# A change to a kernel

A Trainium2 kernel in Tile. Each change is traced through the code before it is run; then its result is given, and at the end why.

## The inputs

From the reference program:

~~~python
D_MODEL = 1024
BATCH = 1
SEQ = 1024
DEPTH = 1
D_FF = 2816
SSM_WIDTH = 512
SSM_GROUP = 16
SSM_GROUPS = SSM_WIDTH // SSM_GROUP
SSM_STATE = 64
DT_MIN = 1e-3
DT_MAX = 1e-1
ATT_HEADS = 8
ATT_HEAD_DIM = 64
ATT_WIDTH = ATT_HEADS * ATT_HEAD_DIM
GRID_W = 64
WIN_H = 8
WIN_W = 16
IN_COLS = SSM_WIDTH + 3 * ATT_WIDTH + 2 * D_MODEL
SPLITS = (SSM_WIDTH,
          SSM_WIDTH + ATT_WIDTH,
          SSM_WIDTH + 2 * ATT_WIDTH,
          SSM_WIDTH + 3 * ATT_WIDTH,
          SSM_WIDTH + 3 * ATT_WIDTH + D_MODEL)
EPS = 1e-6
NEG_INF = -1e30
kernel_name = "hybrid_s5_natten_macaron_encoder"
~~~

The reference program's inputs, by name, type and shape:

~~~text
x: float32 [1, 1024, 1024]
ffn1_norm: float32 [1, 1024]
ffn1_w_gate: float32 [1, 1024, 2816]
ffn1_w_up: float32 [1, 1024, 2816]
ffn1_w_down: float32 [1, 2816, 1024]
mix_norm: float32 [1, 1024]
w_in: float32 [1, 1024, 4096]
ssm_a_re_fwd: float32 [1, 32, 64]
ssm_a_im_fwd: float32 [1, 32, 64]
ssm_log_dt_fwd: float32 [1, 32]
ssm_b_re_fwd: float32 [1, 32, 64, 16]
ssm_b_im_fwd: float32 [1, 32, 64, 16]
ssm_c_re_fwd: float32 [1, 32, 16, 64]
ssm_c_im_fwd: float32 [1, 32, 16, 64]
ssm_a_re_bwd: float32 [1, 32, 64]
ssm_a_im_bwd: float32 [1, 32, 64]
ssm_log_dt_bwd: float32 [1, 32]
ssm_b_re_bwd: float32 [1, 32, 64, 16]
ssm_b_im_bwd: float32 [1, 32, 64, 16]
ssm_c_re_bwd: float32 [1, 32, 16, 64]
ssm_c_im_bwd: float32 [1, 32, 16, 64]
ssm_d: float32 [1, 512]
ssm_w_glu: float32 [1, 512, 512]
ssm_b_glu: float32 [1, 512]
att_rpb: float32 [1, 8, 15, 31]
w_branch_ssm: float32 [1, 512, 1024]
w_branch_att: float32 [1, 512, 1024]
w_out: float32 [1, 1024, 1024]
ffn2_norm: float32 [1, 1024]
ffn2_w_gate: float32 [1, 1024, 2816]
ffn2_w_up: float32 [1, 1024, 2816]
ffn2_w_down: float32 [1, 2816, 1024]
final_norm: float32 [1024]
~~~

## The kernel

This version passes the check below. Parts that the changes do not touch are left out, as marked.

~~~python
import itertools
import math
import concourse.bass as bass
import concourse.tile as tile
from concourse import mybir
F32 = mybir.dt.float32
F32R = mybir.dt.float32r
I32 = mybir.dt.int32
AF = mybir.ActivationFunctionType
ALU = mybir.AluOpType
PSUM = bass.MemoryType.PSUM
DRAM = bass.MemoryType.DRAM
P = 128
KD = 8
NT = 1024
HALF = 512
NF = 22
BLOCKS = [1, 3, 3, 3, 3, 3, 3, 3]
EPS = 1e-6
BIG = 1e30
G1, GM, G2, GF, DS, BG = 0, 8, 16, 24, 32, 36
NVEC = 40
NG = 32
NB = 16
RL = 240
PACE = 6
LAG = 4
FILL = (24, 3, 3)
FETCH = 36
GELU = (12, 8)
LEAD = (40,110)
def hs(half):
    return slice(half * HALF, half * HALF + HALF)
class Weights:
    def __init__(self, nc, pool):
        self.nc, self.pool = nc, pool
        self.units, self.loaded, self.split, self.at = [], 0, 0, 0
        self.raw, self.parts = {}, {}
    def plan(self, src):
        self.units.append(src)
    def load(self, upto):
        while self.loaded < min(upto, len(self.units)):
            src = self.units[self.loaded]
            n = src.shape[1]
            raw = self.pool.tile([P, 1024], F32, tag="wr", name="wr", bufs=3)
            self.nc.sync.dma_start(out=raw[:, :n], in_=src)
            self.raw[self.loaded] = (raw, n)
            self.loaded += 1
    def _split(self, upto):
        nc = self.nc
        while self.split < min(upto, len(self.units)):
            self.load(self.split + 1)
            raw, n = self.raw.pop(self.split)
            hi = self.pool.tile([P, 1024], F32R, tag="wh", name="wh", bufs=4)
            lo = self.pool.tile([P, 1024], F32R, tag="wl", name="wl", bufs=4)
            nc.scalar.copy(hi[:, :n], raw[:, :n])
            nc.vector.tensor_tensor(out=lo[:, :n], in0=raw[:, :n], in1=hi[:, :n].bitcast(F32), op=ALU.subtract)
            self.parts[self.split] = (hi, lo)
            self.split += 1
            self.load(self.split + 3)
    def next(self, ahead=2):
        self._split(self.at + 1 + ahead)
        got = self.parts.pop(self.at)
        self.at += 1
        return got
class Body:
    def __init__(self, nc, tc, a, out, dbg=None):
        self.nc, self.tc, self.a, self.out, self.dbg = nc, tc, a, out, dbg or {}
    def mm(self, out, lhsT, rhs, start=True, stop=True):
        self.nc.tensor.matmul(out, lhsT, rhs, start=start, stop=stop)
    def bank(self, name="ps"):
        return self.psum.tile([P, HALF], F32, tag="ps", name=name, bufs=8)
    def pair(self, dt, name, pool=None, tag="b"):
        pool = pool or self.big
        return [pool.tile([P, HALF], dt, tag=tag, name=f"{name}{i}") for i in (0, 1)]
    def square_add(self, st, h, eng=None):
        nc = self.nc
        if "acc" not in st:
            st["acc"] = self.const.tile([P, HALF], F32, tag="acc", name="acc", bufs=2)
            nc.scalar.activation(out=st["acc"], in_=h, func=AF.Square)
        else:
            sq = self.const.tile([P, HALF], F32, tag="sq", name="sq", bufs=2)
            nc.scalar.activation(out=sq, in_=h, func=AF.Square)
            (eng or nc.gpsimd).tensor_tensor(out=st["acc"], in0=st["acc"], in1=sq, op=ALU.add)
    def rsqrt(self, y, ps, t, m):
        nc = self.nc
        nc.scalar.activation(out=t, in_=ps, func=AF.Sqrt, bias=self.eps[:, 0:1])
        nc.vector.tensor_scalar(out=m, in0=ps, scalar1=EPS, scalar2=None, op0=ALU.add)
        nc.vector.reciprocal(y, t)
        nc.vector.tensor_tensor(out=t, in0=y, in1=y, op=ALU.mult)
        nc.vector.scalar_tensor_tensor(out=t, in0=t, scalar=-0.5, in1=m, op0=ALU.mult, op1=ALU.mult)
        nc.vector.scalar_tensor_tensor(out=y, in0=t, scalar=1.5, in1=y, op0=ALU.add, op1=ALU.mult)
    def rstd(self, st, half, then=None):
        nc = self.nc
        ps = self.bank()
        for t in range(4):
            self.mm(ps[:, 2 * t : 2 * t + 2], st["acc"][:, t * P : t * P + P], self.ones[:, 0:2])
        new = lambda n: self.const.tile([P, 8], F32, tag=n, name=n, bufs=2)
        y = self.rt[half] = new("rt")
        self.rsqrt(y, ps[:, 0:8], new("rtt"), new("rtm"))
        diag = self.const.tile([P, HALF], F32, tag="sq", name="diag", bufs=2)
# ... lines 102 to 106 left out
        def spread():
            ps = self.bank()
            self.mm(ps, self.ones, diag)
            self.rs[half] = self.const.tile([P, HALF], F32, tag="rs", name="rs", bufs=2)
            nc.scalar.copy(self.rs[half], ps)
            if then:
                then()
        self.defer(1, spread)
    def enter(self, h, k, half, gcol, u, pool, tag):
        nc = self.nc
        n = 16 if tag == "act" else None
        hi = pool.tile([P, HALF], F32R, tag=tag, name="uh", bufs=n)
        lo = pool.tile([P, HALF], F32R, tag=tag, name="ul", bufs=n)
        g = self.vecs[:, gcol + k : gcol + k + 1]
        nc.scalar.activation(out=hi, in_=h[k][half], func=AF.Copy, scale=g)
        nc.vector.scalar_tensor_tensor(
            out=lo, in0=h[k][half], scalar=g, in1=hi.bitcast(F32), op0=ALU.mult, op1=ALU.subtract
        )
        u[0][k][half], u[1][k][half] = hi, lo
    def new_u(self):
        return [[None, None] for _ in range(KD)], [[None, None] for _ in range(KD)]
    def defer(self, n, fn):
        self.later.append([n, fn])
    def poke(self):
        for item in list(self.later):
            item[0] -= 1
            if item[0] <= 0:
                self.later.remove(item)
                item[1]()
    def split(self, hi, lo, x):
        self.nc.scalar.copy(hi, x)
        self.nc.vector.tensor_tensor(out=lo, in0=x, in1=hi.bitcast(F32), op=ALU.subtract)
    def normed(self, h, gcol, u, place):
        sts = [{}, {}]
        def parts(d, half):
            self.enter(h, d, half, gcol, u, *place[half])
        def done(d, half):
            if half == 0 and d:
                parts(d - 1, 0)
            self.square_add(sts[half], h[d][half])
            if d == KD - 1:
                if half == 0:
                    parts(d, 0)
                else:
                    for k in range(KD):
                        parts(k, 1)
                self.defer(2, lambda: self.rstd(sts[half], half))
        done.sts = sts
        return done
    def passes(self, banks, w, cols, xh, xl, ks, halves=(0, 1), first=True, last=True):
        wh, wl = w
        n = len(ks)
        for part, xs in ((wh, (xh, xl)), (wl, (xh,))):
            for i, k in enumerate(ks):
                for j, x in enumerate(xs):
                    for half in halves:
                        st = first and part is wh and i == 0 and j == 0
                        sp = last and part is wl and i == n - 1
                        self.mm(banks[half], part[:, cols(i)], x[k][half], st, sp)
                        yield
    def run(self, gen):
        for _ in gen:
            pass
# ... lines 170 to 182 left out
    def ffn(self, h, uh, ul, done, side, fresh=False):
        nc, W = self.nc, self.W
        tile_f = {}
        col = lambda i: slice(i * P, i * P + P)
        def evac(f, gate, up, half):
            sg = self.tmp.tile([P, HALF], F32, tag="t1", name="sg", bufs=2)
            a = self.tmp.tile([P, HALF], F32, tag="t2", name="a", bufs=2)
            nc.vector.tensor_tensor(out=sg, in0=gate, in1=self.rs[half], op=ALU.mult)
            nc.scalar.activation(out=sg, in_=sg, func=AF.Silu)
            nc.vector.tensor_tensor(out=a, in0=up, in1=self.rs[half], op=ALU.mult)
            nc.vector.tensor_tensor(out=a, in0=a, in1=sg, op=ALU.mult)
            self.split(tile_f[f][0][half], tile_f[f][1][half], a)
        held, ended = [], []
        def settle():
            while held:
                evac(*held.pop(0))
        def gate_up(f):
            tile_f[f] = (self.pair(F32R, "ah"), self.pair(F32R, "al"))
            wg = W.next()
            wu = W.next() if f == 0 and fresh else None
            for halves in ((0,), (1,)) if f < 1 + fresh else ((0, 1),):
                g = {half: self.bank() for half in halves}
                u = None
                if wu and halves == (0,):
                    u = {0: self.bank()}
                    for k in range(KD):
                        for banks, w in ((g, wg), (u, wu)):
                            self.run(self.passes(banks, w, lambda i: col(k), uh, ul, [k], halves, k == 0, k == KD - 1))
                else:
                    self.run(self.passes(g, wg, col, uh, ul, range(KD), halves))
                self.poke()
                if f == 1 and halves == (1,):
                    settle()
                wu = wu or W.next()
                if not u:
                    u = {half: self.bank() for half in halves}
                    self.run(self.passes(u, wu, col, uh, ul, range(KD), halves))
                self.poke()
                held.extend((f, g[half], u[half], half) for half in halves)
            if f == 0 and not fresh:
                while self.later:
                    self.poke()
            if f or not fresh:
                settle()
            side()
        def down(f0, n, halves, final):
            xh = [tile_f[f0 + i][0] for i in range(n)]
            xl = [tile_f[f0 + i][1] for i in range(n)]
            for dp in range(4):
                w = W.next()
                while ended:
                    done(*ended.pop(0))
                for d in (0, 1):
                    banks = {half: self.bank() for half in halves}
                    c = lambda i: slice(i * 256 + d * P, i * 256 + d * P + P)
                    self.run(self.passes(banks, w, c, xh, xl, range(n), halves))
                    for half in halves:
                        t = h[2 * dp + d][half]
                        nc.vector.scalar_tensor_tensor(
                            out=t, in0=banks[half], scalar=0.5, in1=t, op0=ALU.mult, op1=ALU.add
                        )
                        if final:
                            ended.append((2 * dp + d, half))
                self.poke()
                side()
        f0, prev = 0, None
        for n in BLOCKS:
            for i in range(n):
                gate_up(f0 + i)
                if i == 0 and prev:
                    down(*prev, (0, 1), False)
            prev = (f0, n)
            f0 += n
        down(*prev, (0,), True)
        down(*prev, (1,), True)
        while ended:
            done(*ended.pop(0))
    def ssm_params(self, pool, keep):
        nc = self.nc
        raw = pool.tile([P, 3, NG], F32, name="sraw")
        nc.sync.dma_start(out=raw, in_=self.a["ssm_p"])
        are, aim, ldt = raw[:, 0, :], raw[:, 1, :], raw[:, 2, :]
        count = [0]
        def new():
            count[0] += 1
            return pool.tile([P, NG], F32, tag="sp", name=f"sp{count[0]}", bufs=14)
        def tt(x, y, op, out=None):
            out = new() if out is None else out
            nc.vector.tensor_tensor(out=out, in0=x, in1=y, op=op)
            return out
        def ts(x, s1, op0, s2=None, op1=None, out=None):
            out = new() if out is None else out
            if op1 is None:
                nc.vector.tensor_scalar(out=out, in0=x, scalar1=s1, scalar2=None, op0=op0)
            else:
                nc.vector.tensor_scalar(out=out, in0=x, scalar1=s1, scalar2=s2, op0=op0, op1=op1)
            return out
        def stt(x, s, y, op0, op1, out=None):
            out = new() if out is None else out
            nc.vector.scalar_tensor_tensor(out=out, in0=x, scalar=s, in1=y, op0=op0, op1=op1)
            return out
        MAGIC = 12582912.0
        def nearest(x, scale):
            n = ts(x, scale, ALU.mult, MAGIC, ALU.add)
            return ts(n, MAGIC, ALU.subtract, out=n)
        def exp(x):
# ... lines 289 to 300 left out
            e = pool.tile([P, NG], I32, tag="se", name="se", bufs=1)
# ... lines 302 to 343 left out
        L = pool.tile([P, 2, 9, NG], F32, name="lpow")
        def cmul(o, x, y, n):
            t = pool.tile([P, 4, NG], F32, tag="sc", name="sc", bufs=2)
            u = pool.tile([P, 4, NG], F32, tag="sc", name="sc", bufs=2)
            t, u = t[:, :n], u[:, :n]
            tt(x[0], y[0], ALU.mult, out=t)
            tt(x[1], y[1], ALU.mult, out=u)
            tt(t, u, ALU.subtract, out=o[0])
            tt(x[0], y[1], ALU.mult, out=t)
            tt(x[1], y[0], ALU.mult, out=u)
            tt(t, u, ALU.add, out=o[1])
        def lam(k, n=1):
            return (L[:, 0, k : k + n, :], L[:, 1, k : k + n, :])
        def wide(k, n):
            return tuple(x.to_broadcast([P, n, NG]) for x in lam(k))
# ... lines 359 to 371 left out
        self.f = keep.tile([P, 2, NG], F32, name="sf")
# ... lines 373 to 375 left out
        tt(ni, are, ALU.mult, out=u)
# ... lines 377 to 380 left out
        self.rho = keep.tile([P, NG], F32, name="rho")
# ... lines 382 to 384 left out
        self.rot = keep.tile([P, 7, 2, NG], F32, name="rot")
# ... lines 386 to 392 left out
        self.PW = keep.tile([P, 2, 8, NG], F32, name="pw")
        self.PO = keep.tile([P, 2, 8, NG], F32, name="po")
# ... lines 395 to 400 left out
    def ssm_k0(self, q):
        nc, pool = self.nc, self.ssm
        gs = slice(8 * q, 8 * q + 8)
        bc = pool.tile([P, 8, 64], F32, name="k0bc", bufs=1)
        nc.sync.dma_start(out=bc, in_=self.a["ssm_bc"][:, gs, :])
        yield
        bb = pool.tile([P, 4, P], F32, name="k0bb", bufs=1)
        t = pool.tile([P, P], F32, tag="lt", name="k0t", bufs=1)
# ... lines 409 to 415 left out
        ps = self.bank()[:, :P]
        self.mm(ps, bb[:, 0], bb[:, 2], True, False)
        self.mm(ps, bb[:, 1], bb[:, 3], False, True)
        o = pool.tile([P, P], F32, name="k0o", bufs=1)
# ... lines 420 to 426 left out
    def bbar(self, ore, oim, bc, gs, t, eng):
        n = bc.shape[1]
        fr = self.f[:, 0, gs].unsqueeze(2).to_broadcast([P, n, 16])
        fi = self.f[:, 1, gs].unsqueeze(2).to_broadcast([P, n, 16])
        br, bi = bc[:, :, 0:16], bc[:, :, 16:32]
        m = lambda o, x, y, op: eng.tensor_tensor(out=o, in0=x, in1=y, op=op)
        m(ore, br, fr, ALU.mult)
        m(t, bi, fi, ALU.mult)
        m(ore, ore, t, ALU.subtract)
        m(oim, bi, fr, ALU.mult)
        m(t, br, fi, ALU.mult)
        m(oim, oim, t, ALU.add)
    def load_bc(self, b):
        self.bc = self.ssm.tile([P, 2, 64], F32, tag="bc", name="bc", bufs=2)
        self.nc.sync.dma_start(out=self.bc, in_=self.a["ssm_bc"][:, 2 * b : 2 * b + 2, :])
    def ssm_prep(self, b):
# ... lines 443 to 447 left out
        pad = pool.tile([P, 2, 2, 2, 16], F32, tag="pad", name="pad", bufs=1)
        bb = pool.tile([P, 2, 2, 16], F32, tag="bb", name="bb", bufs=1)
        t = pool.tile([P, 2, 16], F32, tag="bt", name="bt", bufs=1)
# ... lines 451 to 456 left out
        nci = pool.tile([P, 2, 16], F32, tag="nci", name="nci", bufs=1)
# ... lines 458 to 461 left out
        le = pool.tile([P, 2, 2, 8, 16], F32, tag="le", name="le", bufs=1)
        lo = pool.tile([P, 2, 2, 8, 16], F32, tag="lo", name="lo", bufs=4)
# ... lines 464 to 468 left out
        ):
            t = pool.tile([P, 2, 8, 16], F32, tag=tag, name=tag, bufs=1)
# ... lines 471 to 478 left out
    def ssm_table(self, b):
        nc, pool, st = self.nc, self.ssm, self.ss[b]
        m = lambda o, x, y, op: nc.vector.tensor_tensor(out=o, in0=x, in1=y, op=op)
        if b % 2 == 0:
            tab = self.tab = pool.tile([P, 2, 4, P], F32, tag="tab", name="tab", bufs=1)
# ... lines 484 to 486 left out
            for i in range(7):
# ... lines 488 to 490 left out
                y = pool.tile([P, 2, 4, 64], F32, tag="tb", name="ty", bufs=1)[:, :, :, 0:n]
# ... lines 492 to 495 left out
                m(new[:, 1], new[:, 1], y[:, 0], ALU.add)
        st["tab"] = (self.tab, slice(2 * (b % 2), 2 * (b % 2) + 2))
    def ssm_operands(self, b):
        nc, pool, st = self.nc, self.ssm, self.ss[b]
        ps = self.bank()
        for c in (0, 1):
            for g in (0, 1):
                o = (2 * c + g) * P
                nc.tensor.transpose(ps[:, o : o + P], st["le"][:, c, g].rearrange("p s c -> p (s c)"), self.ident)
        let = pool.tile([P, 2, 2, P], F32, tag="let", name="let", bufs=2)
        nc.scalar.copy(let.rearrange("p a b c -> p (a b c)"), ps)
        st["let"] = let
        ps = self.bank()[0:32, 0 : 2 * P]
        for g in (0, 1):
            for c in (0, 1):
# ... lines 511 to 517 left out
        o = pool.tile([32, 2, P], F32, tag="ko", name="ko", bufs=1)
# ... lines 519 to 522 left out
    def ssm_loads(self, b):
        nc, pool, st = self.nc, self.ssm, self.ss[b]
        st["m"] = pool.tile([P, 2, P], F32, tag="mm", name="sm", bufs=3)
        st["u"] = pool.tile([P, 2, P], F32, tag="su", name="su", bufs=3)
        nc.sync.dma_start(out=st["u"], in_=self.zs[b])
        for g in (0, 1):
            src = bass.AP(
                tensor=self.rows.tensor, offset=self.rows.offset + (2 * b + g) * 16 * RL, ap=[[16, 8], [RL, 16], [1, P]]
            )
            nc.sync.dma_start(out=st["m"][:, g], in_=src)
    def ssm_enter(self, b):
        nc, pool, st = self.nc, self.ssm, self.ss[b]
        ps = self.bank().rearrange("p (c g j) -> p c g j", c=2, g=2)
        for c in (0, 1):
            for g in (0, 1):
                self.mm(ps[:, c, g], st["let"][:, c, g], st["u"][:, g])
        e = pool.tile([P, 2, 2, P], F32, tag="ev", name="ev", bufs=1)
        nc.scalar.copy(e[0:64], ps[0:64])
        nc.scalar.copy(e[64:128].rearrange("p c g j -> p (c g) j"), ps[64:128].rearrange("p c g j -> p (c g) j")[:, :, ::-1])
        st["e"] = e
    def rotate(self, x, st):
        nc, pool = self.nc, self.ssm
        tab, gs = st["tab"]
        c = tab[:, 0, gs, :].rearrange("p g j -> p (g j)")
        s = tab[:, 1, gs, :].rearrange("p g j -> p (g j)")
        ta = pool.tile([P, 2, 2 * P], F32, tag="ta", name="ta", bufs=1)
        tb = pool.tile([P, 2, 2 * P], F32, tag="tb", name="tb", bufs=1)
        xx = x.rearrange("p c g j -> p c (g j)")
        nc.vector.tensor_tensor(out=ta, in0=xx, in1=c.unsqueeze(1).to_broadcast([P, 2, 2 * P]), op=ALU.mult)
        nc.vector.tensor_tensor(out=tb, in0=xx, in1=s.unsqueeze(1).to_broadcast([P, 2, 2 * P]), op=ALU.mult)
        return ta, tb
    def ssm_scan(self, b):
        nc, pool, st = self.nc, self.ssm, self.ss[b]
        ta, tb = self.rotate(st["e"], st)
        yield
        w = pool.tile([P, 2, 2, P], F32, tag="ev", name="ww", bufs=1)
        f = lambda x: x.rearrange("p g j -> p (g j)")
# ... lines 560 to 567 left out
        ta, tb = self.rotate(w, st)
        yield
        s = self.sx
        f = lambda x: x.rearrange("p c (g j) -> p c g j", g=2)
# ... lines 572 to 579 left out
    def ssm_leave(self, b):
        nc, pool, st = self.nc, self.ssm, self.ss.pop(b)
        ps = self.bank()[:, 0 : 2 * P]
        for g in (0, 1):
            o = ps[:, g * P : g * P + P]
            self.mm(o, st["m"][:, g], st["u"][:, g], True, False)
            for c in (0, 1):
                self.mm(o, st["lo"][:, c, g].rearrange("p t c -> p (t c)"), st["s"][:, c, g], False, c == 1)
        y = pool.tile([P, 2, P], F32, tag="sy", name="sy", bufs=1)
        nc.scalar.copy(y.rearrange("p g j -> p (g j)"), ps)
# ... lines 590 to 592 left out
    def ssm_steps(self):
        self.sx = self.ssm.tile([P, 2, 2, P], F32, name="sx", bufs=1)
        self.nc.vector.memset(self.sx, 0.0)
        self.load_bc(0)
        k0 = [self.ssm_k0(q) for q in range(4)]
        next(k0[0])
        for n in range(NB + 4):
            if 0 <= n - 2 < NB:
                self.ssm_loads(n - 2)
            if 0 <= n - 3 < NB:
                self.ssm_enter(n - 3)
            yield
            scan = self.ssm_scan(n - 3) if 0 <= n - 3 < NB else iter(())
            next(scan, None)
            yield
            if 0 <= n - 4 < NB:
                self.ssm_leave(n - 4)
            yield
            next(scan, None)
            yield
            next(scan, None)
            if 0 <= n - 1 < NB:
                self.ssm_operands(n - 1)
            if n == 1 or (n % 4 == 0 and 0 < n < NB):
                next(k0[n // 4])
            yield
            if n < NB:
                self.ssm_prep(n)
            if n % 4 == 2 and n // 4 < 3:
                next(k0[n // 4 + 1])
            if n == 0 or (n % 4 == 3 and n // 4 < 3):
                next(k0[(n + 1) // 4])
            yield
            if 0 <= n - 2 < NB:
                self.ssm_table(n - 2)
            yield
    def plan_mix(self, W):
        a = self.a
# ... lines 631 to 634 left out
        for i in range(8):
            W.plan(a["w_v"][i % 4])
        for hp in range(4):
            W.plan(a["w_in"][4 + hp])
            W.plan(a["w_in"][8 + hp])
        for i in range(4):
            W.plan(a["w_glu"][i])
# ... lines 642 to 645 left out
    def ssm_inputs(self, u, pool, side):
        nc, W = self.nc, self.W
        col = lambda i: slice(i * P, i * P + P)
        view = lambda x: x.rearrange("p (c s r) -> p c s r", c=4, s=8)
        for c in range(4):
            w = W.next()
            z = pool.tile([P, NT], F32, tag="z", name="z", bufs=2)
            zv = z.rearrange("p (s r c) -> p c s r", s=8, r=16)
            waiting = []
            for halves in ((0,), (1,)) if c == 0 else ((0, 1),):
                banks = {half: self.bank() for half in halves}
                self.run(self.passes(banks, w, col, *u, range(KD), halves))
                self.poke()
                waiting += banks.items()
            while self.later:
                self.poke()
            for half, ps in waiting:
# ... lines 663 to 674 left out
    def gates(self, u):
        nc, W = self.nc, self.W
        for c in range(16):
            w = W.next()
            banks = [self.bank(), self.bank()]
            yield from self.passes(banks, w, lambda i: slice(i * P, i * P + P), *u, range(KD))
            for half in (0, 1):
                g = self.ssm.tile([P, HALF], F32, tag="g", name="g", bufs=2)
                nc.scalar.copy(g, banks[half])
                nc.sync.dma_start(out=self.gs[c, :, hs(half)], in_=g)
    def values(self, u, V):
        nc, W = self.nc, self.W
        for half in (0, 1):
            banks = [self.bank() for _ in range(4)]
            for q in range(4):
                wh, wl = W.next()
                for part, xs in ((wh, u), (wl, u[:1])):
                    for i in (0, 1):
                        k = 2 * q + i
                        for j, x in enumerate(xs):
                            for t in range(4):
                                self.mm(
                                    banks[t], x[k][half][:, t * P : t * P + P], part[:, i * HALF : i * HALF + HALF],
                                    k == 0 and j == 0 and part is wh, k == KD - 1 and part is wl,
                                )
                                yield
            for t in range(4):
                v = self.big.tile([P, HALF], F32, tag="b", name="V")
                nc.scalar.activation(out=v, in_=banks[t], func=AF.Copy, scale=self.rt[half][:, 2 * t : 2 * t + 1])
                V.append(v)
    def heads(self, u):
        nc, W = self.nc, self.W
        box = {}
        def queries_keys(hp, own, stage):
            got = []
            for which in (0, 1):
                w = W.next()
                banks = [self.bank(), self.bank()]
                if hp == 3 and which:
                    for k in range(KD):
                        yield from self.passes(
                            banks, w, lambda i: slice(k * P, k * P + P), *u, [k], (0, 1), k == 0, k == KD - 1
                        )
                else:
                    yield from self.passes(banks, w, lambda i: slice(i * P, i * P + P), *u, range(KD))
                place = (self.big, "b", None) if own else (self.mix, "qk", 8)
                hi, lo = ([place[0].tile([P, HALF], F32R, tag=place[1], name="qk", bufs=place[2]) for _ in (0, 1)] for _ in (0, 1))
                scale = 1.0 if which else -0.125
                for half in (0, 1):
                    t = stage.tile([P, HALF], F32, tag="st", name="qt", bufs=4)
                    nc.vector.tensor_tensor(out=t, in0=banks[half], in1=self.rs[half], op=ALU.mult)
                    nc.scalar.activation(out=hi[half], in_=t, func=AF.Copy, scale=scale)
                    nc.vector.scalar_tensor_tensor(
                        out=lo[half], in0=t, scalar=scale, in1=hi[half].bitcast(F32), op0=ALU.mult, op1=ALU.subtract
                    )
                got.append((hi, lo))
            box[hp] = got
        return queries_keys, box
    def attend(self, V, queries_keys, box, y, s, at):
        nc, pool = self.nc, self.mix
        def fill(n=0):
            for _ in range(n):
                if next(filler, "end") == "end":
                    return
        bm = self.bm
        def window(c):
            return max(c - 1, 0), min(c + 1, 7)
        def scores(h, c):
            (qh, ql), (kh, kl) = box[h // 2]
            e = h % 2
            r = slice(64 * e, 64 * e + 64)
            lo, hi = window(c)
            ps = self.bank()
            q = slice((c % 4) * P, (c % 4) * P + P)
            runs = []
            for half in (0, 1):
                a, b = max(lo, 4 * half), min(hi, 4 * half + 3)
                if a <= b:
                    runs.append((half, a, b))
            for half, a, b in runs:
                o = ps[:, (a - lo) * P : (b - lo + 1) * P]
                kk = slice((a - 4 * half) * P, (b - 4 * half + 1) * P)
                for i, (x, y) in enumerate(((qh, kh), (ql, kh), (qh, kl))):
                    self.mm(o, x[c // 4][r, q], y[half][r, kk], i == 0, i == 2)
            return ps
        def soften(h, c, ps):
            lo, hi = window(c)
            n = (hi - lo + 1) * P
            t = bm[h][0 if 0 < c < 7 else 1]
            f0 = P if c == 0 else 0
            s = pool.tile([P, 384], F32, tag="s", name="s", bufs=LAG + 2)
            sm = pool.tile([P, 4], F32, tag="sm", name="sm", bufs=LAG + 2)
            nc.vector.tensor_tensor_reduce(
                out=s[:, :n], in0=ps[:, :n], in1=t[:, f0 : f0 + n], scale=1.0, scalar=3.0e38,
                op0=ALU.add, op1=ALU.min, accum_out=sm[:, 0:1],
            )
            nc.scalar.activation(
                out=s[:, :n], in_=s[:, :n], func=AF.Exp, bias=sm[:, 0:1], scale=-1.0, accum_out=sm[:, 1:2]
            )
            return s, sm
        def normalise(c, got):
            s, sm = got
            lo, hi = window(c)
            n = (hi - lo + 1) * P
            nc.vector.reciprocal(sm[:, 2:3], sm[:, 1:2])
            nc.vector.tensor_scalar(out=s[:, :n], in0=s[:, :n], scalar1=sm[:, 2:3], scalar2=None, op0=ALU.mult)
            return s
        def turn(c, s):
            lo, hi = window(c)
            n = hi - lo + 1
            ps = self.bank()
            for i in range(n):
                nc.tensor.transpose(ps[:, i * P : i * P + P], s[:, i * P : i * P + P], self.ident)
            pt = pool.tile([P, 384], F32, tag="pt", name="pt", bufs=4)
            nc.scalar.copy(pt[:, : n * P], ps[:, : n * P])
            return pt
        out = {}
        def values(h, c, pt):
            lo, hi = window(c)
            r = slice(64 * (h % 2), 64 * (h % 2) + 64)
            half = c // 4
            if c % 4 == 0:
                out["ps"] = self.bank()
            o = out["ps"][r, (c % 4) * P : (c % 4) * P + P]
            d = slice(h * 64, h * 64 + 64)
            for i in range(lo, hi + 1):
                self.mm(o, V[i][:, d], pt[:, (i - lo) * P : (i - lo + 1) * P], i == lo, i == hi)
            if c % 4 == 3 and h < 6:
                t = pool.tile([P, HALF], F32, tag="yh", name="yh", bufs=2)
                nc.vector.tensor_copy(t[r], out["ps"][r])
                nc.sync.dma_start(out=self.ya[h // 2, r, hs(half)], in_=t[r])
            elif c % 4 == 3:
                for x in at:
                    if h == 6:
                        x[3][half] = self.big.tile([P, HALF], F32R, tag="b", name="at")
                self.split(at[0][3][half][r], at[1][3][half][r], out["ps"][r])
        items = [(h, c) for h in range(8) for c in range(8)]
        jobs = [(y, self.sd, i, half, 0.5) for i in range(4) for half in (0, 1)]
        jobs += [(at, self.ya, i, half, 1.0) for i in range(3) for half in (0, 1)]
        stage, loaded = {}, []
        end = len(items)
        held, ending = [], iter(())
        filler = itertools.chain(*(queries_keys(hp, hp % 2 == 0, pool) for hp in (1, 2, 3)), self.glu(y, held))
        for n in range(end + LAG + 2):
            if n % 8 == 4 and n // 8 + 1 < 8:
                self.bias(n // 8 + 1)
            fill(FILL[0] if n < 1 else 0)
            if n < end:
                stage[n] = soften(*items[n], scores(*items[n]))
            if n == end - 1:
                ending = self.glu_end(held, s)
                self.run(filler)
            if 0 <= n - 1 < end:
                stage[n - 1] = normalise(items[n - 1][1], stage[n - 1])
            if n >= end:
                next(ending, None)
            fill(FILL[1])
            if 0 <= n - LAG < end:
                stage[n - LAG] = turn(items[n - LAG][1], stage[n - LAG])
            fill(FILL[2])
            if 0 <= n - LAG - 2 < end:
                values(*items[n - LAG - 2], stage.pop(n - LAG - 2))
            if n >= FETCH:
                if loaded and n > FETCH + 1 and (len(jobs) < 4 or len(jobs) > 4 or n > 61):
                    self.fetched(loaded.pop(0))
                if jobs and len(loaded) < 2:
                    loaded.append(self.fetch(jobs.pop(0), pool))
        self.run(ending)
        while jobs or loaded:
            if loaded:
                self.fetched(loaded.pop(0))
            if jobs:
                loaded.append(self.fetch(jobs.pop(0), pool))
    def bias(self, h):
        nc, pool = self.nc, self.pre
        raw = pool.tile([P, 384], F32, tag="raw", name="raw", bufs=1)
        src = self.a["rpb"][h]
        nc.sync.dma_start(out=raw, in_=bass.AP(tensor=src.tensor, offset=src.offset, ap=[[1, P], [1, 384]]))
        self.bm[h] = []
        for i in (0, 1):
            t = pool.tile([P, 384], F32, tag="bm", name="bm", bufs=4)
            nc.gpsimd.tensor_tensor(out=t, in0=self.mask[:, i, :], in1=raw[:, ::-1], op=ALU.subtract)
            self.bm[h].append(t)
    def ssm_outputs(self, i):
        nc = self.nc
        y = self.tmp.tile([P, NT], F32, tag="y", name="y", bufs=2)
        nc.sync.dma_start(out=y, in_=self.ys[i * P : i * P + P])
        return y
    def gelu(self):
        nc = self.nc
        view = lambda x: x.rearrange("p (t r c) -> p c t r", t=4, r=16)
        ys, fs, qs = {}, {}, {}
        ys[0] = self.ssm_outputs(0)
        yield
        for n in range(9):
            i, j = n // 2, n % 2
            if n < 8:
                if j == 0:
                    if i < 3:
                        ys[i + 1] = self.ssm_outputs(i + 1)
                    fs[i] = [self.tmp.tile([P, HALF], F32, tag="yf", name="yf", bufs=4) for _ in (0, 1)]
                yj = ys[i][:, hs(j)]
                q = qs[n] = self.tmp.tile([P, HALF], F32, tag="gq", name="gq", bufs=2)
# ... lines 878 to 880 left out
            if n:
                i, j = (n - 1) // 2, (n - 1) % 2
                q, yj = qs.pop(n - 1), ys[i][:, hs(j)]
                nc.scalar.activation(out=q, in_=q, func=AF.Tanh, scale=math.sqrt(2.0 / math.pi))
                for half in (0, 1):
                    fv = fs[i][half].rearrange("p (c t r) -> p c t r", c=4, t=8)
                    c = slice(4 * half, 4 * half + 4)
                    nc.vector.scalar_tensor_tensor(
                        out=fv[:, :, 4 * j : 4 * j + 4], in0=view(q)[:, c], scalar=1.0, in1=view(yj)[:, c],
                        op0=ALU.add, op1=ALU.mult,
                    )
                if j:
                    for half in (0, 1):
                        nc.sync.dma_start(out=self.sd[i, :, hs(half)], in_=fs[i][half])
            yield
    def glu(self, y, held):
        nc, W = self.nc, self.W
        for d in range(4):
            w = W.next()
            banks = [self.bank(), self.bank()]
            yield from self.passes(banks, w, lambda i: slice(i * P, i * P + P), *y, range(4))
            for half in (0, 1):
                t, g = (self.big.tile([P, HALF], F32, tag="b", name="gy") for _ in (0, 1))
                nc.scalar.activation(
                    out=g, in_=banks[half], func=AF.Identity, bias=self.vecs[:, BG + d : BG + d + 1]
                )
                nc.gpsimd.tensor_tensor(
                    out=t, in0=y[0][d][half].bitcast(F32), in1=y[1][d][half].bitcast(F32), op=ALU.add
                )
                held.append((d, half, g, t))
    def glu_end(self, held, s):
        nc = self.nc
        for _, _, g, _ in held:
            nc.scalar.activation(out=g, in_=g, func=AF.Sigmoid)
        yield
        for d, half, g, t in held:
            nc.vector.tensor_tensor(out=t, in0=t, in1=g, op=ALU.mult)
            hi, lo = (self.big.tile([P, HALF], F32R, tag="b", name="sp") for _ in (0, 1))
            self.split(hi, lo, t)
            s[0][d][half], s[1][d][half] = hi, lo
            yield
    def fetch(self, job, pool):
        t = pool.tile([P, HALF], F32, tag="st", name="ft", bufs=4)
        self.nc.sync.dma_start(out=t, in_=job[1][job[2], :, hs(job[3])])
        return job, t
    def fetched(self, got):
        (out, _, i, half, scale), t = got
        nc = self.nc
        hi, lo = (self.big.tile([P, HALF], F32R, tag="b", name="fp") for _ in (0, 1))
        nc.scalar.activation(out=hi, in_=t, func=AF.Copy, scale=scale)
        nc.vector.scalar_tensor_tensor(
            out=lo, in0=t, scalar=scale, in1=hi.bitcast(F32), op0=ALU.mult, op1=ALU.subtract
        )
        out[0][i][half], out[1][i][half] = hi, lo
    def merge(self, s, a):
        nc, W = self.nc, self.W
        mh, ml, g, bs, ba = [], [], {}, {}, {}
        def load():
            if loads:
                d, half = loads.pop(0)
                ready.append((d, half))
                for i in (0, 1):
                    t = self.tmp.tile([P, HALF], F32, tag="gl", name="gl", bufs=6) if d else self.big.tile(
                        [P, HALF], F32, tag="b", name="gl"
                    )
                    g[d, i, half] = t
                    nc.sync.dma_start(out=t, in_=self.gs[8 * i + d, :, hs(half)])
        def scaled(u):
            for i in (0, 1):
                t = g[u[0], i, u[1]]
                nc.vector.tensor_tensor(out=t, in0=t, in1=self.rs[u[1]], op=ALU.mult)
        def sigmoid(u):
            for i in (0, 1):
                t = g[u[0], i, u[1]]
                nc.scalar.activation(out=t, in_=t, func=AF.Sigmoid)
        def product(x, w, o, half, ks=range(4), ps=None):
            banks = {half: ps or self.bank()}
            col = lambda i: slice((o + ks[i]) * P, (o + ks[i]) * P + P)
            self.run(self.passes(banks, w, col, *x, ks, (half,), 0 in ks, 3 in ks))
            return banks[half]
        loads = [(d, half) for d in range(KD) for half in (0, 1)]
        ready = []
        for _ in range(5):
            load()
        for _ in range(4):
            scaled(ready[0])
            sigmoid(ready.pop(0))
        ahead = [W.next(), W.next(1)]
        for d in (0, 1):
            for half in (0, 1):
                ba[d, half] = product(a, ahead[d], 4, half, (0, 1, 2))
        for d in (0, 1):
            for half in (0, 1):
                bs[d, half] = product(s, ahead[d], 0, half)
        for d in range(KD):
            w = ahead.pop(0) if ahead else W.next()
            pool, tag, n = (self.big, "b", None) if d < 4 else (self.tmp, "act", 16)
            hi, lo = ([pool.tile([P, HALF], F32R, tag=tag, name="m", bufs=n) for _ in (0, 1)] for _ in (0, 1))
            for half in (0, 1):
                x, y = g.pop((d, 0, half)), g.pop((d, 1, half))
                ps = bs.pop((d, half)) if d < 2 else product(s, w, 0, half)
                nc.vector.tensor_tensor(out=x, in0=x, in1=ps, op=ALU.mult)
                ps = product(a, w, 4, half, (3,), ba.pop((d, half))) if d < 2 else product(a, w, 4, half)
                nc.vector.tensor_tensor(out=y, in0=y, in1=ps, op=ALU.mult)
                nc.gpsimd.tensor_tensor(out=x, in0=x, in1=y, op=ALU.add)
                u = ready.pop(0) if d and ready else None
                if u:
                    scaled(u)
                self.split(hi[half], lo[half], x)
                if u:
                    sigmoid(u)
                if d:
                    load()
            mh.append(hi)
            ml.append(lo)
        return mh, ml
    def project(self, m, h, done):
        nc, W = self.nc, self.W
        for half in (0, 1):
            for d in range(KD):
                w = W.next()
                ps = {half: self.bank()}
                self.run(self.passes(ps, w, lambda i: slice(i * P, i * P + P), *m, range(KD), (half,)))
                self.poke()
                nc.vector.tensor_tensor(out=h[d][half], in0=h[d][half], in1=ps[half], op=ALU.add)
                done(d, half)
    def build(self):
        nc, tc, a = self.nc, self.tc, self.a
        pool = lambda name, bufs=1, **kw: tc.tile_pool(name=name, bufs=bufs, **kw)
        with pool("const") as const, pool("w", 3) as wp, pool("big", 48) as big, pool("dram", space=DRAM) as dram, pool(
            "psum", 8, space=PSUM
        ) as psum, tc.manual_schedule():
# ... lines 1013 to 1015 left out
            scratch = lambda name, shape: dram.tile(shape, F32, name=name)
# ... lines 1017 to 1028 left out
            self.vecs = const.tile([P, NVEC], F32, name="vecs")
# ... lines 1030 to 1036 left out
            self.ident = const.tile([P, P], F32, name="ident")
            nc.sync.dma_start(out=self.ident, in_=a["ident"])
            self.ones = const.tile([P, P], F32, name="ones")
            nc.vector.memset(self.ones, 1.0 / NT)
            self.eps = const.tile([P, 1], F32, name="eps")
# ... lines 1042 to 1044 left out
            with pool("ffn1", 2) as self.tmp:
                u = self.new_u()
                place = ((self.tmp, "act"), (big, "b"))
                for half in (0, 1):
                    for k in range(KD):
                        self.enter(h, k, half, G1, u, *place[half])
                        if half == 0 and k < 2:
                            W._split(k + 1)
                W._split(3)
# ... lines 1054 to 1059 left out
                def done1(d, half):
                    mix_done(d, half)
                    nc.sync.dma_start(out=self.hd[d][:, hs(half)], in_=h[d][half])
                self.ffn(h, *u, done1, nothing, True)
            with pool("keep") as keep:
                with pool("sp") as sp:
                    g = self.ssm_params(sp, keep)
                    self.ssm_inputs(um, sp, lambda: (next(g, None), next(g, None), next(g, None)))
                    self.run(g)
                with pool("ssm") as self.ssm:
                    self.ss = {}
                    g = self.ssm_steps()
                    V = []
                    rest = itertools.chain(self.gates(um), self.values(um, V))
                    for n, _ in enumerate(rest):
                        if n % PACE == 0 and not LEAD[0] < n < LEAD[1] and next(g, "end") == "end":
                            break
                    self.run(g)
            yp, s, at = (([[None, None] for _ in range(4)], [[None, None] for _ in range(4)]) for _ in (0, 1, 2))
            with pool("pre") as self.pre:
                self.bm = {}
                self.mask = self.pre.tile([P, 2, 384], F32, name="mask")
                nc.sync.dma_start(out=self.mask, in_=a["mask"])
                with pool("glu") as self.tmp:
                    queries_keys, box = self.heads(um)
                    g = self.gelu()
                    next(g)
                    self.bias(0)
                    rest = itertools.chain(rest, queries_keys(0, True, self.tmp))
                    for n, _ in enumerate(rest):
                        if n > GELU[0] and n % GELU[1] == 0:
                            next(g, None)
                    self.run(g)
                with pool("mix") as self.mix:
                    self.attend(V, queries_keys, box, yp, s, at)
            with pool("ffn2", 2) as self.tmp:
                m = self.merge(s, at)
                h = [self.pair(F32, "h2") for _ in range(KD)]
                for half in (0, 1):
# ... lines 1099 to 1103 left out
                def finish(half):
                    for k in range(KD):
                        t = h[k][half]
                        eng = nc.vector if half and k % 3 < 2 else nc.gpsimd
                        eng.tensor_tensor(out=t, in0=t, in1=self.rs[half], op=ALU.mult)
                        nc.sync.dma_start(out=self.out[k][:, hs(half)], in_=t)
                def done2(d, half):
                    t = h[d][half]
                    self.square_add(sts[half], t, nc.vector if half else nc.gpsimd)
                    nc.scalar.activation(out=t, in_=t, func=AF.Copy, scale=self.vecs[:, GF + d : GF + d + 1])
                    if d == KD - 1:
                        self.defer(1, lambda: self.rstd(sts[half], half, lambda: finish(half)))
                self.ffn(h, *u, done2, nothing)
                while self.later:
                    self.poke()
def layout(inputs):
# ... lines 1120 to 1122 left out
    def tiles(w, n=P):
        k, m = w.shape
        return c(w.reshape(k // P, P, m // n, n).transpose(2, 1, 0, 3).reshape(m // n, P, k // P * n))
    a = {}
    x = f["x"][0].reshape(16, 64, 1024).transpose(2, 1, 0)
# ... lines 1128 to 1146 left out
    a["ssm_p"] = c(np.stack([both("ssm_a_re").T, both("ssm_a_im").T, dt.T], axis=1))
    bs = [both(n).transpose(1, 0, 2) for n in ("ssm_b_re", "ssm_b_im")]
    cs = [
        np.concatenate([f[f"{n}_fwd"][0], f[f"{n}_bwd"][0]], axis=2).transpose(2, 0, 1) for n in ("ssm_c_re", "ssm_c_im")
    ]
    a["ssm_bc"] = c(np.concatenate(bs + cs, axis=2))
    r = f["att_rpb"][0].transpose(0, 2, 1)
    flat = np.zeros((8, 520), r.dtype)
# ... lines 1155 to 1162 left out
    a["ident"] = np.eye(P, dtype=np.float32)
    return a
def program(nc, arrays):
    a = {
        n: nc.dram_tensor(f"in_{n}", v.shape, mybir.dt.from_np(v.dtype), kind="ExternalInput").ap()
        for n, v in arrays.items()
    }
    out = nc.dram_tensor("out", (KD, P, NT), F32, kind="ExternalOutput").ap()
    with tile.TileContext(nc) as tc:
        Body(nc, tc, a, out).build()
def kernel(**inputs):
    import numpy as np
    import concourse.bacc as bacc
    from concourse.bass_utils import run_bass_kernel_spmd
    arrays = layout(inputs)
    nc = bacc.Bacc("TRN2", target_bir_lowering=False, num_devices=1)
    program(nc, arrays)
    r = run_bass_kernel_spmd(nc, [{f"in_{n}": v for n, v in arrays.items()}], core_ids=[0])
    y = np.asarray(r.results[0]["out"]).reshape(1024, 64, 16).transpose(2, 1, 0).reshape(1, 1024, 1024)
    return np.ascontiguousarray(y)
~~~

## The check

Each version is built for the chip and then run in the instruction-level simulator with its race detector on. The run must end, and the outputs must be finite and agree with the reference within bounds. A version can fail by a data race, a semaphore race, a deadlock, NaN or inf, wrong values, a read of memory that it has not written, or a refusal by the build. The simulator fills memory that was never written with NaN and refuses most reads of bytes that still belong to an earlier tile. Tile gives a tile its slot at its first write; tiles of one tag take their slots in the order in which the code first writes them, while other ready work may be reordered; a deadlock over slots is found when the kernel is built.

## Change 1, to the kernel above

~~~diff
--- before.py
+++ after.py
@@ -27,6 +27,8 @@
 LAG = 4
 FILL = (24, 3, 3)
 FETCH = 36
+GLU = 43
+LATE = 58
 GELU = (12, 8)
 LEAD = (40,110)
 def hs(half):
@@ -734,8 +736,8 @@
         nc, pool = self.nc, self.mix
         def fill(n=0):
             for _ in range(n):
-                if next(filler, "end") == "end":
-                    return
+                if next(filler, "end") == "end" and not jobs and not loaded:
+                    next(ahead, None)
         bm = self.bm
         def window(c):
             return max(c - 1, 0), min(c + 1, 7)
@@ -814,7 +816,10 @@
         stage, loaded = {}, []
         end = len(items)
         held, ending = [], iter(())
-        filler = itertools.chain(*(queries_keys(hp, hp % 2 == 0, pool) for hp in (1, 2, 3)), self.glu(y, held))
+        filler = itertools.chain(
+            *(queries_keys(hp, hp % 2 == 0, pool) for hp in (1, 2, 3)), self.glu(y, held)
+        )
+        ahead = self.merge_ahead(at)
         for n in range(end + LAG + 2):
             if n % 8 == 4 and n // 8 + 1 < 8:
                 self.bias(n // 8 + 1)
@@ -823,28 +828,24 @@
                 stage[n] = soften(*items[n], scores(*items[n]))
             if n == end - 1:
                 ending = self.glu_end(held, s)
-                self.run(filler)
             if 0 <= n - 1 < end:
                 stage[n - 1] = normalise(items[n - 1][1], stage[n - 1])
             if n >= end:
                 next(ending, None)
-            fill(FILL[1])
+            fill(FILL[1] + (n > GLU) + (n > LATE))
             if 0 <= n - LAG < end:
                 stage[n - LAG] = turn(items[n - LAG][1], stage[n - LAG])
-            fill(FILL[2])
+            fill(FILL[2] + (n > LATE))
             if 0 <= n - LAG - 2 < end:
                 values(*items[n - LAG - 2], stage.pop(n - LAG - 2))
-            if n >= FETCH:
-                if loaded and n > FETCH + 1 and (len(jobs) < 4 or len(jobs) > 4 or n > 61):
+            for _ in range(2 * (n >= FETCH + 2) - (n > GLU)):
+                if loaded and (len(jobs) != 4 or n > LATE):
                     self.fetched(loaded.pop(0))
+            for _ in range(2 * (n >= FETCH) - (n > GLU)):
                 if jobs and len(loaded) < 2:
                     loaded.append(self.fetch(jobs.pop(0), pool))
+        self.run(ahead)
         self.run(ending)
-        while jobs or loaded:
-            if loaded:
-                self.fetched(loaded.pop(0))
-            if jobs:
-                loaded.append(self.fetch(jobs.pop(0), pool))
     def bias(self, h):
         nc, pool = self.nc, self.pre
         raw = pool.tile([P, 384], F32, tag="raw", name="raw", bufs=1)
@@ -932,9 +933,17 @@
             out=lo, in0=t, scalar=scale, in1=hi.bitcast(F32), op0=ALU.mult, op1=ALU.subtract
         )
         out[0][i][half], out[1][i][half] = hi, lo
+    def merge_ahead(self, a):
+        W = self.W
+        ahead, ba = self.ahead = [W.next(), W.next(1)], {}
+        for d in (0, 1):
+            banks = [self.bank(), self.bank()]
+            yield from self.passes(banks, ahead[d], lambda i: slice((4 + i) * P, (5 + i) * P), *a, range(3), (0, 1), True, False)
+            for half in (0, 1):
+                ba[d, half] = banks[half]
     def merge(self, s, a):
         nc, W = self.nc, self.W
-        mh, ml, g, bs, ba = [], [], {}, {}, {}
+        mh, ml, g, bs = [], [], {}, {}
         def load():
             if loads:
                 d, half = loads.pop(0)
@@ -965,10 +974,7 @@
         for _ in range(4):
             scaled(ready[0])
             sigmoid(ready.pop(0))
-        ahead = [W.next(), W.next(1)]
-        for d in (0, 1):
-            for half in (0, 1):
-                ba[d, half] = product(a, ahead[d], 4, half, (0, 1, 2))
+        ahead, ba = self.ahead
         for d in (0, 1):
             for half in (0, 1):
                 bs[d, half] = product(s, ahead[d], 0, half)
~~~

### Trace

1. The diff, hunk by hunk.
   - Two constants are added, `GLU = 43` and `LATE = 58`.
   - `fill`: at the end of `filler` it no longer returns. Once `jobs` and `loaded` are empty it steps `ahead`.
   - `filler` is only reformatted, and `ahead = self.merge_ahead(at)` is created.
   - The loop loses `self.run(filler)` at n = 63. Fill counts rise after 43 and 58, `fetched` and `fetch` get new counts (tags "st" and "b"), and the closing `while jobs or loaded` becomes `self.run(ahead)`.
   - `merge_ahead` is new: two weights and four banks of tag "ps".
   - `merge` takes `ahead, ba` from `self.ahead`.

2. Names. `fill` closes over `jobs`, `loaded`, `filler` and `ahead`, all bound before its first call in the loop. `ahead, ba = self.ahead = [W.next(), W.next(1)], {}` builds one tuple, unpacks it, and stores that same tuple, so `merge` sees the filled dict. It runs at the first `next`, and `self.run(ahead)` forces it in any case.

3. Does the filler finish before `glu_end` needs `held`? A `passes` over 8 ks with two halves yields 32 + 16 = 48. Each `queries_keys` yields 96, three give 288, and `glu` gives 4 × 24 = 96, 384 in all. Calls: 24 at n = 0, plus 6 per trip for n = 0..43, is 288. Trips 44..56 at 7 reach 379, and n = 57 makes calls 380 to 386. The 385th call runs the last `glu` evacuation and ends the chain. `held` therefore has 8 entries at n = 57, six trips before `ending` is built at 63, and the removed `self.run(filler)` would have had nothing left.

4. Is `box` ready in time? hp = 1 is stored at call 97, and n = 16 begins after 120 calls. hp = 2 is stored at 193, and n = 32 begins after 216. hp = 3 is stored at 289, the first call of n = 44, and is needed at n = 48. All are in time.

5. Is `y` filled before `glu` reads it at call 289? Before n = 38 the `fetched` count is 0. At n = 36 jobs go from 14 to 12 with two loaded; n = 37 does nothing. At n = 38, 39, 40 and 41 two are consumed and two fetched, leaving jobs at 10, 8, 6 and 4. All eight `sd` jobs are entered by n = 41, so the first `glu` matmul at n = 44 reads tiles already set.

6. The last six jobs. From n = 42 `len(jobs) != 4` is false, so two stay loaded until `n > LATE`. At n = 59 the range is one: entry 8 is consumed, entry 10 fetched. Then 60, 61 and 62 consume 9, 10 and 11 and fetch 11, 12 and 13. n = 63 consumes 12, and n = 64 consumes 13. Nothing is left, so the deleted closing loop had no work. Source check: `ya[2]` is complete at item 47, which `values` handles at n = 53; its fetches are at 61 and 62. `ya[0]`, fetched at 41, is complete at n = 21, and `ya[1]` at 37 against fetches at 59 and 60.

7. Tag "st", four slots. Two `ft` tiles wait from 41 to 59 while hp = 3 writes two `qt` tiles at n = 44. That is four at most, and each `qt` ends with its two readers. It fits.

8. Tag "b", 48 slots: does faster fetching exhaust it? After hp = 2, taking all 32 `um` tiles to be there, the set is 32 + V 8 + hp2 8 = 48, full. The hp = 3 key pass runs k outermost from call 241, six calls per k, each k ending four `um` tiles. By the end of n = 38, 258 calls have emitted k = 0, 1, 2: 12 tiles ended, and `fetched` needs 4. n = 39: 16 ended, 8 needed. n = 41: 24 ended, 16 needed. Every need follows enough releases in program order.

9. Later "b" load. At n = 43, V 8 + hp2 8 + y 16 = 32. hp2 ends with the scores of item 47 at the top of n = 47, ahead of call 313 that writes the first `glu` pair. At n = 57 there are V 8 + y 16 + 16 = 40, plus two `at[..][3]` tiles. `y` then ends. By n = 64: V 8 + glu 16 + at 16 = 40. `glu_end` adds two and ends two each step. There is room, so no slot cycle arises here.

10. When does `ahead` run, and are its operands set? `loaded` empties at the end of n = 64, so it starts at n = 65. Each trip gives 5 + 4 calls. Each d yields 3 × 2 × 2 + 3 × 2 = 18, so 36 yields end with n = 68. It reads `at[0]` and `at[1]` for k = 0, 1, 2, all entered by n = 64. k = 3, whose writes end at n = 69, is not read.

11. Are the numbers the same as the removed product? The old columns were `(4 + ks[i]) * P` with ks (0, 1, 2); the new are `(4 + i) * P`. Flags: `first` true gives start on the first matmul of each half's own bank, and `last` false matches `3 in ks` false. The later `product(a, w, 4, half, (3,), ...)` still passes first false and last true. The Trainium skill's PSUM page says a `first_mm` clears bits over the whole bank, so sharing a bank would be fatal; each partial sum has its own [128, 512] fp32 tile, 2 KiB, exactly one bank.

12. Banks. At n = 65 two `ba` banks open, and two more at call 19 in n = 67. Beside them live one `turn` bank and one `values` bank, 6 of 8; scores stopped at n = 63. In `merge` the four `bs` banks make 8, and nothing else is opened before the d = 0 and d = 1 releases. Would a strict rotation of eight refuse a long-held bank? A query pair is held for 8 trips while some 16 score and turn banks are opened in the same tag, so slots are taken from the free ones, and holding `ba` is no cycle.

13. Weights. Say the first merge unit is m. `W.next()` splits up to m + 2, and `W.next(1)` asks for the same bound. Units m, m+1 and m+2 take three of four "wh"/"wl" slots, with m-1 and earlier ended by `glu`. At d = 2 units m+3 and m+4 are wanted, after `merge` has read m and m+1. Unit order stays glu, then merge, since `ahead` starts only after `filler` ends. No consumer of weights lies between.

14. Neighbours on the engines. The new matmuls read only the weight pool and "b" tiles, both of pools open past `mix`, so closing `mix` and `pre` does not touch them. The extra split work on ScalarE and VectorE at n = 65 depends on an earlier load and on "wh"/"wl" slots whose readers in `glu` stand earlier in program order. No operand, dtype or shape is new.

15. Forecast. The riskiest new access is the early matmul on `at` into banks held until `merge`. It is closed by `not jobs and not loaded`, which first holds after n = 64, and by the bank count of 6, then 8. Partly unseen lines of `build` leave a little doubt on the "b" tally, but the printed counts leave margin. A pass is expected.

Verdict before the run: it passes the check (chance of passing: 91 in 100).

### Result

The version passed the check.

## Why change 1 passed

A near version deadlocked:

~~~text
DeadlockException: Deadlock detected!
Tile fp_9077 (needed by I-9079, InstActivation from kernel.py::930) is waiting for a slot of tag 'b' of pool 'big' (bufs=48); all of that tag's slots are held by V_8626, V_8628, V_8630, V_8632, V_8822, V_8824, V_8826, V_8828, qk_8929, qk_8930, qk_8931, qk_8932, qk_8997, qk_8998, qk_8999, qk_9000, uh_4541, uh_4577, uh_4585, uh_4621, uh_4629, uh_4665, uh_4673, uh_4680, uh_4844, uh_4848, uh_4852, uh_4856, uh_4860, uh_4864, uh_4868, uh_4872, ul_4542, ul_4578, ul_4586, ul_4622, ul_4630, ul_4666, ul_4674, ul_4681, ul_4845, ul_4849, ul_4853, ul_4857, ul_4861, ul_4865, ul_4869, ul_4873.
[cut]
~~~

From that version to this one:

~~~diff
--- before.py
+++ after.py
@@ -737,6 +737,6 @@
         def fill(n=0):
             for _ in range(n):
-                if next(filler, "end") == "end":
-                    return
+                if next(filler, "end") == "end" and not jobs and not loaded:
+                    next(ahead, None)
         bm = self.bm
         def window(c):
@@ -818,6 +818,7 @@
         held, ending = [], iter(())
         filler = itertools.chain(
-            *(queries_keys(hp, hp % 2 == 0, pool) for hp in (1, 2, 3)), self.glu(y, held), self.merge_ahead(at)
+            *(queries_keys(hp, hp % 2 == 0, pool) for hp in (1, 2, 3)), self.glu(y, held)
         )
+        ahead = self.merge_ahead(at)
         for n in range(end + LAG + 2):
             if n % 8 == 4 and n // 8 + 1 < 8:
@@ -832,17 +833,17 @@
             if n >= end:
                 next(ending, None)
-            fill(FILL[1] + (n > GLU))
+            fill(FILL[1] + (n > GLU) + (n > LATE))
             if 0 <= n - LAG < end:
                 stage[n - LAG] = turn(items[n - LAG][1], stage[n - LAG])
-            fill(FILL[2])
+            fill(FILL[2] + (n > LATE))
             if 0 <= n - LAG - 2 < end:
                 values(*items[n - LAG - 2], stage.pop(n - LAG - 2))
-            for _ in range((n >= FETCH + 2) + (n < GLU)):
+            for _ in range(2 * (n >= FETCH + 2) - (n > GLU)):
                 if loaded and (len(jobs) != 4 or n > LATE):
                     self.fetched(loaded.pop(0))
-            for _ in range((n >= FETCH) + (n < GLU)):
+            for _ in range(2 * (n >= FETCH) - (n > GLU)):
                 if jobs and len(loaded) < 2:
                     loaded.append(self.fetch(jobs.pop(0), pool))
-        self.run(filler)
+        self.run(ahead)
         self.run(ending)
     def bias(self, h):
~~~

The tightest place is tag "b" of pool "big", with 48 slots. When `attend` starts, the 32 `uh`/`ul` tiles, eight `V` and eight `qk` fill all 48, as the message lists. Each `fetched` needs two more.

The line that keeps it right is `for _ in range(2 * (n >= FETCH + 2) - (n > GLU))`, which is zero before n = 38. By the fills of n = 38, 258 filler calls have issued. The last key pass starts at call 241 with k outermost, so three values of k are finished and 12 tiles have their last reader, against four needed. At n = 39, 40 and 41 the counts are 16 against 8, 20 against 12, and 24 against 16.

The near version had `(n >= FETCH + 2) + (n < GLU)` and `(n >= FETCH) + (n < GLU)`. Both are 1 from n = 0, so a job is fetched at n = 0 and entered at n = 1, after 36 filler calls. No holder has had its last reader by then: the `qk` tiles, likely pair 0's, serve scores through n = 15. `fp_9077` waits on reads that stand later in program order.

The rule is in the message: a tile needs a free slot of its tag. The kernel before the change was protected by `if n >= FETCH:`.

On a chip. No chip run of this version is shown, and a pass in the simulator leaves that open.

The trace in hindsight. The forecast was right. Step 8 decided it: it found 48 slots full and set tiles ended against tiles needed for n = 38, 39 and 41. The message confirms its assumption that all 32 `um` tiles are there, listing 16 `uh`, 16 `ul`, eight `V` and eight `qk`. Recounted: 384 filler yields, the end at call 385 in n = 57, the last `fetched` at n = 64, 36 `ahead` yields over n = 65 to 68, and six then eight banks. The pass settles the doubt about the "b" tally; step 12's reading of how slots are reused holds at least in this build. Only the 32 `um` tiles of step 8 rest on left-out lines, those of `build`, and there the message stands in.

To carry over. When a loop's start condition for allocating tiles is rewritten as a count, evaluate the count at the first trips. Compare the slots it needs with the tiles of that tag whose last reader already stands earlier in program order.
